# A change to a kernel

A Trainium2 kernel in raw Bass. Each change is traced through the code before it is run; then its result is given, and at the end why.

## The inputs

From the reference program:

~~~python
D_MODEL = 1024
BATCH = 1
SEQ = 1024
DEPTH = 1
DEC_BATCH = 8
DEC_SEQ = 1
PAST_LEN = 8192
PAGE_SIZE = 128
HGRN_HEADS = 8
HGRN_DK = 128
HGRN_F = HGRN_HEADS * HGRN_DK
HGRN_DV = D_MODEL // HGRN_HEADS
HGRN_V = HGRN_HEADS * HGRN_DV
HGRN_CHUNK = 64
LRU_WIDTH = D_MODEL
LRU_BLOCKS = 8
LRU_BW = LRU_WIDTH // LRU_BLOCKS
LRU_C = 8.0
CONV_W = 4
D_FF = 2816
EPS = 1e-6
IN_SPLITS = (HGRN_F, HGRN_F, HGRN_V, HGRN_V, LRU_WIDTH, LRU_WIDTH, D_MODEL, D_MODEL)
IN_WIDTH = HGRN_F * 2 + HGRN_V * 2 + LRU_WIDTH * 2 + D_MODEL * 2
kernel_name = "hgrn2_rglru_gated_macaron_step"
_drawn_inputs = setup_inputs
def setup_inputs(seed: int = 0) -> dict:
    key = jax.random.key(seed)
    ks = jax.random.split(key, 32)
    f32 = jnp.float32
    nrm = lambda k, shape, s: (jax.random.normal(k, shape, f32) * s)
    gain = lambda k, shape: 1.0 + 0.05 * jax.random.normal(k, shape, f32)
    u = jax.random.uniform(ks[20], (DEPTH, LRU_WIDTH), f32, 0.9, 0.999)
    sl = u ** (1.0 / LRU_C)
    lam = jnp.log(sl) - jnp.log1p(-sl)
    return {
        "x_prompt": nrm(ks[0], (BATCH, SEQ, D_MODEL), 1.0),
        "x_sample": nrm(ks[1], (DEC_BATCH, DEC_SEQ, D_MODEL), 1.0),
        "state_hgrn": nrm(ks[2], (DEPTH, DEC_BATCH, HGRN_HEADS, HGRN_DK, HGRN_DV), 0.5),
        "state_lru": nrm(ks[3], (DEPTH, DEC_BATCH, LRU_WIDTH), 0.5),
        "state_conv": nrm(ks[4], (DEPTH, DEC_BATCH, CONV_W - 1, LRU_WIDTH), 1.0),
        "ffn1_norm": gain(ks[5], (DEPTH, D_MODEL)),
        "ffn1_w_gate": nrm(ks[6], (DEPTH, D_MODEL, D_FF), D_MODEL ** -0.5),
        "ffn1_w_up": nrm(ks[7], (DEPTH, D_MODEL, D_FF), D_MODEL ** -0.5),
        "ffn1_w_down": nrm(ks[8], (DEPTH, D_FF, D_MODEL), D_FF ** -0.5),
        "mix_norm": gain(ks[9], (DEPTH, D_MODEL)),
        "w_in": nrm(ks[10], (DEPTH, D_MODEL, IN_WIDTH), D_MODEL ** -0.5),
        "hgrn_lower_bounds": nrm(ks[11], (DEPTH + 1, HGRN_F), 0.1),
        "hgrn_out_norm": gain(ks[12], (DEPTH, HGRN_V)),
        "conv_w": nrm(ks[13], (DEPTH, CONV_W, LRU_WIDTH), CONV_W ** -0.5),
        "conv_b": nrm(ks[14], (DEPTH, LRU_WIDTH), 0.01),
        "lru_w_a": nrm(ks[15], (DEPTH, LRU_BLOCKS, LRU_BW, LRU_BW), LRU_BW ** -0.5),
        "lru_b_a": nrm(ks[16], (DEPTH, LRU_WIDTH), 0.01),
        "lru_w_x": nrm(ks[17], (DEPTH, LRU_BLOCKS, LRU_BW, LRU_BW), LRU_BW ** -0.5),
        "lru_b_x": nrm(ks[18], (DEPTH, LRU_WIDTH), 0.01),
        "lru_lambda": lam,
        "w_a_up": nrm(ks[21], (DEPTH, HGRN_V, D_MODEL), HGRN_V ** -0.5),
        "w_b_up": nrm(ks[22], (DEPTH, LRU_WIDTH, D_MODEL), LRU_WIDTH ** -0.5),
        "w_out": nrm(ks[23], (DEPTH, D_MODEL, D_MODEL), D_MODEL ** -0.5),
        "ffn2_norm": gain(ks[24], (DEPTH, D_MODEL)),
        "ffn2_w_gate": nrm(ks[25], (DEPTH, D_MODEL, D_FF), D_MODEL ** -0.5),
        "ffn2_w_up": nrm(ks[26], (DEPTH, D_MODEL, D_FF), D_MODEL ** -0.5),
        "ffn2_w_down": nrm(ks[27], (DEPTH, D_FF, D_MODEL), D_FF ** -0.5),
        "final_norm": gain(ks[28], (D_MODEL,)),
    }
def setup_inputs(seed=0):
    import zlib
    import numpy as np
    out = dict(_drawn_inputs(seed))
    spreads = {}
    factors = {'hgrn_out_norm': 3.738, 'lru_b_a': 22.194, 'lru_b_x': 8.0, 'ffn2_norm': 3.013}
    for name, (base, spread) in spreads.items():
        noise = np.random.default_rng([zlib.crc32(name.encode()), seed]).standard_normal(out[name].shape)
        drawn = base * np.exp(spread * noise) if base else spread * noise
        out[name] = __import__('jax').numpy.asarray(drawn.astype(out[name].dtype))
    for name, factor in factors.items():
        out[name] = (out[name] * factor).astype(out[name].dtype)
    return out
~~~

## The kernel

This version passes the check below. Parts that the changes do not touch are left out, as marked.

~~~python
from contextlib import ExitStack
import concourse.bass as bass
from concourse import mybir
ALU = mybir.AluOpType
ACT = mybir.ActivationFunctionType
F32 = mybir.dt.float32
F32R = mybir.dt.float32r
BF16 = mybir.dt.bfloat16
U8 = mybir.dt.uint8
P = 128
D = 1024
KT = D // P
SEQ = 1024
DEC = 8
T = SEQ + DEC
NT = 3
TG = T // NT
FT = 2816 // P
PAIRS = FT // 2
HEADS = 8
# ... lines 21 to 27 left out
SLAB_A = SLAB_FFN1 + FFN_SLABS
SLAB_MA = SLAB_A + 4 * HEADS
SLAB_B = SLAB_MA + 2 * KT
SLAB_MB = SLAB_B + 2 * KT
SLAB_OUT = SLAB_MB + 2 * KT
SLAB_FFN2 = SLAB_OUT + KT
# ... lines 34 to 39 left out
def tg(t):
    return slice(t * TG, (t + 1) * TG)
def wait(eng, sem, value):
    if not (isinstance(value, int) and value <= 0):
        eng.wait_ge(sem, value)
# ... lines 45 to 47 left out
class Slab:
    def __init__(self, first, per, i, c):
        self.number = i * per + (first + c)
        self.pair = i * (per // 2) + (first + c) // 2
        self.buf = (first + c) % 2
# ... lines 53 to 56 left out
def split_hi(act, k, slab, slot):
    act.wait_ge(k.slab_loaded[slab.buf], slab.pair * 16 + 16)
    act.activation(k.w_hi[slot][:, :], k.raw[slab.buf][:, :], ACT.Copy).then_inc(k.slab_hi, 1)
def split_lo(dve, k, slab, slot):
    dve.wait_ge(k.slab_hi, slab.number + 1)
    dve.tensor_tensor(k.w_lo[slot][:, :], k.raw[slab.buf][:, :], k.w_hi[slot][:, :].bitcast(F32),
                      ALU.subtract).then_inc(k.slab_ready, 1)
# ... lines 64 to 71 left out
def product(pe, k, out, slot, hi, lo, cols, tiles=range(KT)):
    for m in tiles:
        last = three(pe, out, weight(k, slot, m), (hi[:, m, cols], lo[:, m, cols]), m == 0, m == KT - 1)
    return last
# ... lines 76 to 81 left out
def norm_rstd(act, k, s, t):
    act.wait_ge(s.mean_ready, t + 1)
    act.activation(k.rstd[:, tg(t)], k.bank[s.bank][:, 0:TG], ACT.Ln, bias=k.eps[:, 0:1]).then_inc(s.ln, 1)
    act.wait_ge(s.ln, t + 1)
    act.activation(k.rstd[:, tg(t)], k.rstd[:, tg(t)], ACT.Exp, scale=-0.5).then_inc(s.rstd_ready, 1)
def norm_hi(act, k, s, t, m):
# ... lines 88 to 110 stand in the diff
def norm_first_scalar(act, k, s):
    for t in range(NT):
        for m in range(KT):
            norm_square(act, k, s, t, m)
        if t:
            norm_rstd(act, k, s, t - 1)
            for m in range(KT):
                norm_hi(act, k, s, t - 1, m)
# ... lines 119 to 123 left out
def norm_low(eng, k, s, t, m):
    eng.wait_ge(s.h_hi, t * KT + m + 1)
    eng.tensor_tensor(k.h_lo[:, m, tg(t)], k.htmp[m % 4][:, :], k.h_hi[:, m, tg(t)].bitcast(F32),
                      ALU.subtract).then_inc(s.h_lo_pool if on_pool(t, m) else s.h_lo, 1)
# ... lines 128 to 154 left out
def norm_apply(dve, k, s, t, m):
    if m == 0:
        dve.wait_ge(s.rstd_ready, t + 1)
    if s.final:
        dve.scalar_tensor_tensor(k.y[:, m, tg(t)], k.x[:, m, tg(t)], k.vec[:, s.gain, m:m + 1],
                                 k.rstd[:, tg(t)], ALU.mult, ALU.mult).then_inc(s.h_ready, 1)
        return
    n = KT * t + m
    if n >= 4:
        dve.wait_ge(s.h_hi, n - 3)
        former = divmod(n - 4, KT)
        if on_pool(*former):
            dve.wait_ge(s.h_lo_pool, lows(*former, True))
        else:
            dve.wait_ge(s.h_lo, lows(*former, False))
    dve.scalar_tensor_tensor(k.htmp[m % 4][:, :], k.x[:, m, tg(t)], k.vec[:, s.gain, m:m + 1],
                             k.rstd[:, tg(t)], ALU.mult, ALU.mult).then_inc(s.h_ready, 1)
    if m and not on_pool(t, m - 1):
        norm_low(dve, k, s, t, m - 1)
    if m == KT - 1 and not on_pool(t, m):
        norm_low(dve, k, s, t, m)
def norm_first_vector(dve, k, s):
    for t in range(NT):
        split_lo(dve, k, Slab(0, 2, 0, t), t)
        for m in range(KT):
# ... lines 180 to 188 stand in the diff
def ffn_slot(s, c):
    return (c + s.shift) % 6
def ffn_tensor(pe, k, s):
    def unit(i, f, t, which):
        u = i * 6 + (3 * f + t)
        slot = ffn_slot(s, 2 * f + (which == "up"))
        if which == "gate":
            wait(pe, s.gate_used, u - 1)
            bank, ready = k.bank[(3 * f + t) % 2], s.gate_ready
        else:
            wait(pe, s.hidden, u - 1)
            bank, ready = k.bank[2 + (3 * f + t) % 2], s.up_ready
        product(pe, k, bank[:, 0:TG], slot, k.h_hi, k.h_lo, tg(t)).then_inc(ready, 1)
    def group(i, first=False, last=False):
# ... lines 203 to 231 left out
    group(0, first=True)
# ... lines 233 to 235 left out
def ffn_scalar(act, k, s):
# ... lines 237 to 246 left out
    def high(i, f, t):
        act.wait_ge(s.hidden, i * 6 + (3 * f + t + 1))
        act.activation(k.hid_hi[:, f, tg(t)], k.hid[(3 * f + t) % 2][:, :], ACT.Copy).then_inc(s.hidden_hi, 1)
    def group(i, first=False, last=False):
# ... lines 251 to 273 left out
    group(0, first=True)
# ... lines 275 to 294 left out
    def group(i, first=False, last=False):
# ... lines 296 to 323 left out
    group(0, first=True)
# ... lines 325 to 327 left out
UNITS = 12
V_UNIT = 6
G_UNIT = 9
def f_or_q(u, core):
    return (u // 3, u % 3) if core else (u % 2, u // 2)
def branch_a(engine, body):
    body(0, True, False)
    body(1, True, True)
# ... lines 336 to 341 stand in the diff
        wait(pe, s.kt_used, h * 9 + n)
        pe.transpose(k.bank[4][:, 0:P], k.ke[:, tok], k.ident[:, :]).then_inc(s.kt_ready, 1)
        wait(pe, s.sc_used, h * 8 + n)
        pe.matmul(k.bank[5][:, 0:P], k.ke[:, tok], k.qe[:, tok], start=True, stop=True).then_inc(s.sc_ready, 1)
    def updates(h, n):
        pe.wait_ge(s.kt_used, h * 9 + (n + 1))
        wait(pe, s.u_used, h * 16 + 2 * n)
# ... lines 349 to 352 left out
    def output(h, n):
        pe.wait_ge(s.state, h * 17 + (2 * n + 2))
        pe.wait_ge(s.sc_used, h * 8 + (n + 1))
        wait(pe, s.o_used, h * 9 + n)
# ... lines 357 to 363 left out
    def slot(h, n):
# ... lines 365 to 368 left out
        if n == 0:
            pe.wait_ge(s.ke_ready, h * 1 + 1)
            pe.wait_ge(s.qe_ready, h * 1 + 1)
# ... lines 372 to 384 left out
        if n == 11:
            pe.wait_ge(s.ss_new, h * 8 + 8)
            pe.wait_ge(s.o_used, h * 9 + 8)
            for b in range(DEC):
# ... lines 389 to 399 stand in the diff
        if core:
            pe.wait_ge(s.ln, (j - 1) * 3 + 3)
        for n in range(TILES + 1):
            rows = min(P, T - n * P)
            last = pe.transpose(k.bank[(6, 7, 4)[n // 4]][0:rows, (n % 4) * P:(n % 4 + 1) * P],
                                k.f[:, n * P:n * P + rows], k.ident[:, :])
            if n in (3, 7, 8):
                last.then_inc(s.vt_ready, 1)
    def iteration(j, proj, core):
        h = j - 1
        def free(c):
            wait(pe, s.unit_used, j * UNITS + (c - 2))
            return k.bank[c % 3]
        for half in range(12):
            u = half // 2
            if proj:
                c, t = f_or_q(u, core)
                if half % 2 == 0:
                    if t == 0:
                        pe.wait_ge(k.slab_ready, Slab(SLAB_A, 4, j, c).number + 1)
                    if not core and c == 0:
                        norm_ready(pe, s.norm, t)
                    bank = free(u)
                last = product(pe, k, bank[:, 0:TG], c, k.h_hi, k.h_lo, tg(t),
                               range(4 * (half % 2), 4 * (half % 2) + 4))
                if half % 2:
# ... lines 426 to 431 stand in the diff
            pe.wait_ge(k.slab_ready, Slab(SLAB_A, 4, j, 2).number + 1)
        for c in range(3):
            if proj:
# ... lines 435 to 441 stand in the diff
            pe.wait_ge(k.slab_ready, Slab(SLAB_A, 4, j, 3).number + 1)
            for t in range(NT):
                bank = free(G_UNIT + t)
                product(pe, k, bank[:, 0:TG], 3, k.h_hi, k.h_lo, tg(t)).then_inc(s.unit_ready, 1)
                if t == 0:
                    turn(j, core)
    branch_a(pe, iteration)
def a_scalar(act, k, s):
    def slot(h, n):
# ... lines 451 to 458 left out
        if n < 9:
# ... lines 460 to 463 left out
            act.activation(k.kt[n % 2][0:rows, :], k.bank[4][0:rows, 0:P], ACT.Copy).then_inc(s.kt_used, 1)
    def iteration(j, proj, core):
        h = j - 1
        for half in range(12):
            u = half // 2
            if proj and half % 2:
                act.wait_ge(s.unit_ready, j * UNITS + (u + 1))
                c, t = f_or_q(u, core)
                if c == 0:
                    act.activation(k.f[:, tg(t)], k.bank[u % 3][:, 0:TG], ACT.Sigmoid).then_inc(s.unit_used, 1)
                else:
                    wait(act, s.qe_ready, j * 1)
# ... lines 476 to 481 stand in the diff
            act.wait_ge(s.o_used, h * 9 + 9)
            wait(act, s.scaled, h * 1)
            act.activation(k.sq[:, :], k.qe[:, :], ACT.Square).then_inc(s.squared, 1)
        if proj:
            act.wait_ge(s.f_ready, j * 1 + 1)
            act.activation(k.b[:, :], k.f[:, 0:SEQ], ACT.Ln).then_inc(s.logf, 1)
# ... lines 488 to 494 stand in the diff
            act.activation(k.b[:, :], k.b[:, :], ACT.Exp).then_inc(s.exp_plus, 1)
        if core:
            act.wait_ge(s.ln, h * 3 + 3)
            act.activation(k.sq[:, :], k.sq[:, :], ACT.Exp, scale=-0.5).then_inc(s.rstd, 1)
        if proj:
            act.wait_ge(s.ke_ready, j * 1 + 1)
        for c in range(3):
            if proj:
                act.wait_ge(s.unit_ready, j * UNITS + (V_UNIT + c + 1))
                act.activation(k.f[:, tg(c)], k.bank[c][:, 0:TG], ACT.Copy).then_inc(s.unit_used, 1)
            if core and c == 1:
# ... lines 506 to 508 left out
                act.activation(k.o_hi[:, bass.ds(h, 1), :].rearrange("p a t -> p (a t)"), k.qe[:, :],
                               ACT.Copy).then_inc(s.out_hi, 1)
        if proj:
            split_hi(act, k, Slab(SLAB_A, 4, j, 6), 2)
            for t in range(NT):
                act.wait_ge(s.unit_ready, j * UNITS + (G_UNIT + t + 1))
                wait(act, s.gated, j * 1)
                act.activation(k.sg[:, tg(t)], k.bank[t][:, 0:TG], ACT.Silu).then_inc(s.unit_used, 1)
                if t == 0:
                    for n, bank in enumerate((6, 7, 4)):
                        act.wait_ge(s.vt_ready, j * 3 + (n + 1))
                        rows, tiles = (P, 4) if n < 2 else (DEC, 1)
# ... lines 521 to 524 left out
def a_vector(dve, k, s):
    def slot(h, n):
# ... lines 527 to 541 left out
        if n in (8, 9):
# ... lines 543 to 545 left out
            dve.tensor_tensor(k.vm[0:DEC, :, :], k.v[0:DEC, 8:9, :].to_broadcast((DEC, 4, P)),
                              k.ident[0:DEC, 4 * q:4 * q + 4].unsqueeze(2).to_broadcast((DEC, 4, P)),
                              ALU.mult).then_inc(s.vm_ready, 1)
        if n in (9, 10):
# ... lines 550 to 552 left out
            for b in range(4 * q, 4 * q + 4):
                dve.scalar_tensor_tensor(k.ss[:, b, :], k.ss[:, b, :], k.el[:, 16 + b:17 + b],
                                         k.bank[6 + q][:, (b % 4) * P:(b % 4 + 1) * P],
                                         ALU.mult, ALU.add).then_inc(s.ss_new, 1)
        if n == 11:
            dve.wait_ge(s.o_ready, h * 9 + 9)
            dve.tensor_copy(k.qe[:, SEQ:T], k.bank[3][:, 0:DEC]).then_inc(s.o_used, 1)
            wait(dve, s.pstate_stored, h * 16)
            dve.wait_ge(s.state, h * 17 + 17)
            dve.tensor_copy(k.s_out[:, :], k.s[0][:, :]).then_inc(s.pstate_ready, 1)
    def iteration(j, proj, core):
        h = j - 1
# ... lines 565 to 575 stand in the diff
            dve.tensor_copy(k.el[:, 16:24], k.f[:, SEQ:T]).then_inc(s.el_s, 1)
            dve.wait_ge(s.logf, j * 1 + 1)
            dve.tensor_tensor_scan(k.b[:, :], k.reset[:, :], k.b[:, :], 0.0, ALU.mult, ALU.add).then_inc(s.cum, 1)
            dve.wait_ge(s.el_s, j * 1 + 1)
            dve.tensor_scalar(k.f[:, :], k.f[:, :], -1.0, 1.0, ALU.mult, ALU.add).then_inc(s.key, 1)
# ... lines 581 to 583 left out
            dve.tensor_tensor(k.ke[:, 0:SEQ], k.ke[:, 0:SEQ], k.f[:, 0:SEQ], ALU.mult).then_inc(s.ke_ready, 1)
            dve.wait_ge(s.exp_plus, j * 1 + 1)
            dve.tensor_copy(k.el[:, 0:16], k.b[:, CHUNK - 1:SEQ:CHUNK]).then_inc(s.el_p, 1)
        if core:
# ... lines 588 to 592 left out
            dve.tensor_tensor(o, o, k.sg[:, :], ALU.mult).then_inc(s.gated, 1)
# ... lines 594 to 620 left out
def a_states(sp, k, s, store, load):
    if store is not None:
        sp.wait_ge(s.ss_new, store * 8 + 8)
        sp.wait_ge(s.o_ready, store * 9 + 9)
        sp.dma_start(k.hgrn_s[bass.ds(store, 1)].rearrange("a p c -> p (a c)"),
                     k.ss[:, :, :].rearrange("p b d -> p (b d)")).then_inc(s.ss_stored, 16)
        sp.wait_ge(s.pstate_ready, store * 1 + 1)
        sp.dma_start(k.hgrn_p[bass.ds(store, 1)].rearrange("a p c -> p (a c)"), k.s_out[:, :])\
            .then_inc(s.pstate_stored, 16)
        sp.wait_ge(s.ss_stored, store * 16 + 16)
# ... lines 631 to 701 stand in the diff
    with engine.Fori(1, KT // 2) as i:
        body(i * 2, 0, i, True)
        body(i * 2 + 1, 1, i, True)
def b_tensor(pe, k, s):
    def gates(j, p, t):
        if t == 0:
            pe.wait_ge(s.conv, j * 8 + 8)
            pe.wait_ge(s.blocks_ready, j * 1 + 1)
        wait(pe, s.gates_used, j * 6 + (2 if t == 2 else 0))
# ... lines 711 to 713 left out
    def block(j, p, i, before):
        for c in range(2):
            pe.wait_ge(k.slab_ready, Slab(SLAB_B, 4, i, 2 * p + c).number + 1)
            for t in range(NT):
                wait(pe, s.unit_used, j * 6 + (3 * c + t - 2))
                product(pe, k, k.bank[t][:, 0:TG], 2 * p + c, k.h_hi, k.h_lo, tg(t)).then_inc(s.unit_ready, 1)
                if before and c == 0:
                    gates(j - 1, 1 - p, t)
# ... lines 722 to 728 stand in the diff
        pool.tensor_copy(k.lw[p][:, :, :], k.lru_w[:, :, bass.ds(j, 1), :].rearrange("p a b d -> p (a b) d"))\
            .then_inc(s.blocks_ready, 1)
# ... lines 731 to 733 left out
    with pool.Fori(1, KT // 2) as i:
        block(i * 2, 0)
        block(i * 2 + 1, 1)
def b_scalar(act, k, s):
    def gates(j, t):
        for c, (dst, bias) in enumerate(((k.rb, BA), (k.ib, BX))):
            wait_apart(act, s.gates_ready, j * 6 + (2 * t + c + 1), s.act_passed)
            act.activation(dst[:, tg(t)], k.bank[3 + 2 * c + t % 2][:, 0:TG], ACT.Sigmoid,
                           bias=k.vec[:, bias, bass.ds(j, 1)]).then_inc(s.gates_used, 1)
    def decay(j):
        wait_apart(act, s.gates_used, j * 6 + 6, s.act_passed)
        act.activation(k.tb[:, :], k.rb[:, :], ACT.Tanh, scale=k.par[:, 2, bass.ds(j, 1)]).then_inc(s.decay, 1)
        act.activation(k.rb[:, :], k.rb[:, :], ACT.Exp, scale=k.par[:, 3, bass.ds(j, 1)]).then_inc(s.decay, 1)
# ... lines 747 to 755 stand in the diff
    def block(j, p, i, before):
        for t in range(NT):
            act.wait_ge(s.unit_ready, j * 6 + (t + 1))
            wait(act, s.conv, j * 8)
            act.activation(k.xr[:, 3 + t * TG:3 + (t + 1) * TG], k.bank[t][:, 0:TG], ACT.Copy).then_inc(s.unit_used, 1)
            if before:
                gates(j - 1, t)
        split_hi(act, k, Slab(SLAB_B, 4, i, 4 + 2 * p), 2 * p)
        if before:
            decay(j - 1)
        for t in range(NT):
            act.wait_ge(s.unit_ready, j * 6 + (3 + t + 1))
# ... lines 768 to 781 stand in the diff
        dve.tensor_tensor(k.ib[:, :], k.ib[:, :], k.xc[:, :], ALU.mult).then_inc(s.gated_in, 1)
    def mult2(j):
        dve.wait_ge(s.decay, j * 3 + 3)
        dve.scalar_tensor_tensor(k.tb[:, :], k.z[:, :], 1.0, k.tb[:, :], ALU.add, ALU.mult).then_inc(s.mult2, 1)
    def tail(j, p):
        one = bass.ds(j, 1)
        dve.wait_ge(s.mult, j * 1 + 1)
        dve.wait_ge(s.gated_in, j * 1 + 1)
        dve.tensor_tensor(k.ib[:, :], k.ib[:, :], k.tb[:, :], ALU.mult).then_inc(s.driven, 1)
        dve.wait_ge(s.driven, j * 1 + 1)
        dve.tensor_tensor_scan(k.tb[:, 0:SEQ], k.rb[:, 0:SEQ], k.ib[:, 0:SEQ], 0.0, ALU.mult, ALU.add)\
            .then_inc(s.states, 1)
        dve.tensor_tensor(k.tb[:, SEQ:T], k.rb[:, SEQ:T], k.h0[:, one, :].rearrange("p a b -> p (a b)"), ALU.mult)\
            .then_inc(s.states, 1)
        dve.wait_ge(s.states, j * 5 + 2)
        dve.tensor_tensor(k.tb[:, SEQ:T], k.tb[:, SEQ:T], k.ib[:, SEQ:T], ALU.add).then_inc(s.states, 1)
        dve.wait_ge(s.states, j * 5 + 3)
        dve.tensor_copy(k.lru_out[:, one, 0:1].rearrange("p a b -> p (a b)"), k.tb[:, SEQ - 1:SEQ]).then_inc(s.states, 1)
        dve.tensor_copy(k.lru_out[:, one, 1:9].rearrange("p a b -> p (a b)"), k.tb[:, SEQ:T]).then_inc(s.states, 1)
        dve.tensor_tensor(k.z[:, :], k.tb[:, :], k.yb[p][:, :], ALU.mult).then_inc(s.ob_ready, 1)
        dve.wait_ge(s.out_hi, j * 1 + 1)
        dve.tensor_tensor(k.o_lo[:, one, :].rearrange("p a t -> p (a t)"), k.z[:, :],
                          k.o_hi[:, one, :].rearrange("p a t -> p (a t)").bitcast(F32), ALU.subtract)\
            .then_inc(s.out_lo, 1)
    def block(j, p, i, before):
# ... lines 807 to 817 left out
        dve.tensor_scalar(k.xc[:, SEQ:T], old(0), w[0], k.vec[:, CB, one], ALU.mult, ALU.add).then_inc(s.conv, 1)
        for n in range(1, 4):
# ... lines 820 to 822 left out
            dve.scalar_tensor_tensor(k.xc[:, SEQ:T], old(n) if n < 3 else k.xr[:, SEQ + 3:T + 3], w[n],
                                     k.xc[:, SEQ:T], ALU.mult, ALU.add).then_inc(s.conv, 1)
# ... lines 825 to 833 left out
        split_lo(dve, k, Slab(SLAB_B, 4, i, 5 + 2 * p), 2 * p + 1)
        if before:
            tail(j - 1, 1 - p)
    s.memory_free(dve)
# ... lines 838 to 882 stand in the diff
            first = 3 * (n - (OUT_UNITS - 4))
            for tile in range(first, first + 3):
                norm_apply(dve, k, s.next_norm, tile // KT, tile % KT)
    for tile in range(12, 2 * KT):
        norm_apply(dve, k, s.next_norm, tile // KT, tile % KT)
    for c in (2, 3):
        split_lo(dve, k, Slab(SLAB_FFN2, 6, 0, c), c - 2)
    for m in range(KT):
        norm_apply(dve, k, s.next_norm, 2, m)
def out_tensor(pe, k, s):
    for n in range(OUT_UNITS):
# ... lines 894 to 900 stand in the diff
            norm_mean(pe, k, s.next_norm, (n - 17) // 4)
def params_scalar(act, k, s):
# ... lines 903 to 905 left out
def params_vector(dve, k, s):
# ... lines 907 to 914 left out
    dve.memset(k.eps[:, :], EPS).then_inc(s.eps, 1)
# ... lines 916 to 937 left out
def build(nc, x_t, w_slabs, lru_w, vec, state_hgrn, state_lru, state_conv, consts,
          y_out, hgrn_p, hgrn_s, lru_out, conv_p, conv_s):
    k = Names(w_slabs=w_slabs, state_hgrn=state_hgrn, hgrn_p=hgrn_p, hgrn_s=hgrn_s)
    k.x_dram = nc.dram_tensor("x_kept", (P, KT * T), F32, kind="Internal").ap()
    k.m_dram = nc.dram_tensor("m_kept", (KT, P, T), F32, kind="Internal").ap()
    x_t = x_t.rearrange("(m p) t -> p m t", p=P)
    y_out = y_out.rearrange("(m p) t -> p m t", p=P)
    class Region:
        def __init__(self, start, end):
            self.at, self.end = start, end
        def put(self, name, shape, dtype):
            size = {F32: 4, F32R: 4, BF16: 2, U8: 1}[dtype]
            for n in shape[1:]:
                size *= n
            t = nc.alloc_sbuf_tensor_at(name, list(shape), dtype, offset=self.at)
            self.at += (size + 31) // 32 * 32
            assert self.at <= self.end, (name, self.at, self.end)
            return t
# ... lines 956 to 960 left out
    k.eps = fixed.put("eps", [P, 1], F32)
    k.consts = fixed.put("consts", [P, 4, P], F32)
    k.ident, k.ones_d, k.ones_h = (k.consts[:, n, :] for n in range(3))
# ... lines 964 to 971 left out
    k.h_hi = acts.put("h_hi", [P, KT, T], F32R)
    k.h_lo = acts.put("h_lo", [P, KT, T], F32R)
# ... lines 974 to 976 left out
    k.o_hi = outs.put("o_hi", [P, KT, T], F32R)
    k.o_lo = outs.put("o_lo", [P, KT, T], F32R)
# ... lines 979 to 985 left out
    for n in range(6):
        if n == 4:
            work = ring.at
        k.w_hi.append(ring.put(f"w_hi{n}", [P, KT * P], F32R))
        k.w_lo.append(ring.put(f"w_lo{n}", [P, KT * P], F32R))
    end = 229344
# ... lines 992 to 1011 left out
    k.kt = [r.put(f"kt{n}", [P, P], F32) for n in range(2)]
    k.sc = [r.put(f"sc{n}", [P, P], F32) for n in range(2)]
# ... lines 1014 to 1020 stand in the diff
    k.tb = r.put("tb", [P, T], F32)
    k.ib = r.put("ib", [P, T], F32)
    k.xr = r.put("xr", [P, T + 3], F32)
# ... lines 1024 to 1035 stand in the diff
            return ctx.enter_context(nc.semaphore(name))
        def stage(prefix, names, **fields):
            s = Names(**fields)
            for name in names.split():
                s[name] = sem(f"{prefix}_{name}")
            return s
        k.slab_loaded = [sem("slab_loaded0"), sem("slab_loaded1")]
        for name in ("slab_hi", "slab_ready", "x_spilled", "vec_loaded", "consts_loaded", "lru_w_loaded",
                     "states_loaded", "reset_ready", "par_ready", "stored"):
            k[name] = sem(name)
        x_loaded = [sem(f"x_loaded{t}") for t in range(NT)]
        NORM = "squared added mean_ready ln rstd_ready h_ready h_hi h_lo h_lo_pool"
        FFN = "gate_ready gate_used up_ready hidden hidden_hi hidden_lo down_ready down_used"
        par = stage("par", "arg exp eps")
        n1 = stage("n1", NORM, gain=G1, spill=False, final=False, bank=7)
        nm = stage("nm", NORM, gain=GMIX, spill=True, final=False, bank=3)
        f1 = stage("f1", FFN, first=SLAB_FFN1, next_slabs=4, shift=0, norm=n1, next_norm=nm)
        a = stage("a", "unit_ready unit_used kt_ready kt_used sc_ready sc_used u_ready u_used state o_ready "
                  "o_used ss_new ss_loaded ss_stored pstate_ready pstate_stored vm_ready squared mean_ready ln "
                  "rstd scaled gated out_hi out_lo f_ready logf cum key exp_minus exp_plus el_s el_p ke_s "
# ... lines 1056 to 1069 stand in the diff
            eng.wait_ge(o.unit_used, 1 + (NT * m + t if m < KT // 2 else OUT_UNITS // 2 + 4 * t + m - KT // 2))
        n1.x_ready = lambda eng, t, m: eng.wait_ge(x_loaded[t], 16)
        nm.x_ready = lambda eng, t, m: eng.wait_ge(f1.down_used, (PAIRS - 1) * 24 + 8 * t + m + 1)
        n2.x_ready = out_done
# ... lines 1074 to 1081 stand in the diff
            pe.wait_ge(ma.gate_used, 3 * KT)
            pe.wait_ge(ma.up_used, 3 * KT)
        def b_memory(eng):
            for n in range(2):
# ... lines 1086 to 1099 stand in the diff
            sp.dma_start(k.vec[:, :, :], vec).then_inc(k.vec_loaded, 16)
            sp.dma_start(k.consts[:, :, :], consts).then_inc(k.consts_loaded, 16)
            for n in range(2):
# ... lines 1103 to 1105 left out
            with sp.Fori(1, FFN_SLABS // 2) as i:
# ... lines 1107 to 1133 left out
            for t in range(NT):
                sp.wait_ge(n3.h_ready, (t + 1) * KT)
                sp.dma_start(y_out[:, :, tg(t)], k.y[:, :, tg(t)]).then_inc(k.stored, 16)
            sp.wait_ge(k.stored, 16 * (3 + NT))
            sp.wait_ge(a.ss_stored, 16 * HEADS)
            sp.wait_ge(a.pstate_stored, 16 * HEADS)
        @block.scalar
        def _(act):
            for t in range(NT):
                act.dma_start(k.x[:, :, tg(t)], x_t[:, :, tg(t)]).then_inc(x_loaded[t], 16)
            params_scalar(act, k, par)
            act.wait_ge(par.eps, 1)
            norm_first_scalar(act, k, n1)
            ffn_scalar(act, k, f1)
            a_scalar(act, k, a)
            merge_scalar(act, k, ma)
# ... lines 1150 to 1159 stand in the diff
            norm_first_vector(dve, k, n1)
            ffn_vector(dve, k, f1)
            dve.wait_ge(k.reset_ready, 2)
# ... lines 1163 to 1200 left out
def kernel(**inputs):
# ... lines 1202 to 1205 left out
    def ffn_slabs(n):
        gate, up = (slabs_of_columns(a[f"ffn{n}_w_{w}"][0]) for w in ("gate", "up"))
        down = a[f"ffn{n}_w_down"][0].reshape(FT, P, D)
        order = []
        for i in range(PAIRS):
            for f in (2 * i, 2 * i + 1):
                order += [gate[f], up[f]]
            order += [down[2 * i], down[2 * i + 1]]
        return order
    w_in = slabs_of_columns(a["w_in"][0])
    q, f, v, g, xr, yr, ga, gb = (w_in[KT * n:KT * (n + 1)] for n in range(8))
    order = ffn_slabs(1)
# ... lines 1218 to 1230 stand in the diff
               a["conv_b"][0], *a["conv_w"][0], a["lru_b_a"][0], a["lru_b_x"][0], a["lru_lambda"][0],
               a["hgrn_lower_bounds"][0], a["hgrn_lower_bounds"][1]]
    chunk_of = np.arange(P) // CHUNK
    causal = (chunk_of[:, None] == chunk_of[None, :]) & (np.arange(P)[:, None] <= np.arange(P)[None, :])
    arrays = {
        "x_t": np.ascontiguousarray(np.concatenate([a["x_prompt"][0], a["x_sample"][:, 0]]).T),
        "w_slabs": np.stack(order),
        "lru_w": np.ascontiguousarray(np.stack([a["lru_w_a"][0], a["lru_w_x"][0]]).transpose(2, 0, 1, 3)),
# ... lines 1239 to 1266 left out
~~~

## The check

Each version is built for the chip and then run in the instruction-level simulator with its race detector on. The run must end, and the outputs must be finite and agree with the reference within bounds. A version can fail by a data race, a semaphore race, a deadlock, NaN or inf, wrong values, a read of memory that it has not written, or a refusal by the build. The simulator fills memory that was never written with NaN and refuses most reads of bytes that still belong to an earlier tile.

## Change 1, to the kernel above

~~~diff
--- before.py
+++ after.py
@@ -88,23 +88,27 @@
     if not s.final:
         act.wait_ge(s.h_ready, t * KT + m + 1)
         act.activation(k.h_hi[:, m, tg(t)], k.htmp[m % 4][:, :], ACT.Copy).then_inc(s.h_hi, 1)
-def norm_behind_scalar(act, k, s, splits=lambda: None):
+def norm_behind_scalar(act, k, s, early=False):
     for m in range(KT):
         norm_square(act, k, s, 0, m)
     for m in range(KT):
         norm_square(act, k, s, 1, m)
-        if m == 5:
+        if m == 3:
             norm_rstd(act, k, s, 0)
+    norm_hi(act, k, s, 0, 0)
     for m in range(KT):
-        norm_hi(act, k, s, 0, m)
+        if m + 1 < KT:
+            norm_hi(act, k, s, 0, m + 1)
+        if early and m == KT - 2:
+            norm_rstd(act, k, s, 1)
         norm_square(act, k, s, 2, m)
-        if m == 5:
-            norm_rstd(act, k, s, 1)
     if s.spill:
         act.dma_start(k.x_dram, k.x[:, :, :].rearrange("p m t -> p (m t)")).then_inc(k.x_spilled, 16)
+    if not early:
+        norm_rstd(act, k, s, 1)
     for m in range(KT):
         norm_hi(act, k, s, 1, m)
-    splits()
+def norm_last_scalar(act, k, s):
     norm_rstd(act, k, s, 2)
     for m in range(KT):
         norm_hi(act, k, s, 2, m)
@@ -180,9 +184,11 @@
             norm_apply(dve, k, s, t, m)
     split_lo(dve, k, Slab(0, 2, 0, 3), 3)
 def norm_behind_vector(dve, k, s, add):
+    norm_apply(dve, k, s, 0, 0)
     for m in range(KT):
+        if m + 1 < KT:
+            norm_apply(dve, k, s, 0, m + 1)
         add(m)
-        norm_apply(dve, k, s, 0, m)
     for t in (1, 2):
         for m in range(KT):
             norm_apply(dve, k, s, t, m)
@@ -336,6 +342,8 @@
     with engine.Fori(2, HEADS) as j:
         body(j, True, True)
     body(HEADS, False, True)
+def mean_banks(proj):
+    return (3, 4, 5) if proj else (6, 7, 0)
 def a_tensor(pe, k, s):
     def keys(h, n):
         tok = slice(n * P, (n + 1) * P)
@@ -389,11 +397,11 @@
                 last = pe.matmul(k.bank[3][:, b:b + 1], k.ss[:, b, :], k.qe[:, SEQ + b:SEQ + b + 1],
                                  start=True, stop=True)
             last.then_inc(s.o_ready, 1)
-    def means(h):
+    def means(h, banks):
         pe.wait_ge(s.squared, h * 1 + 1)
         pe.wait_ge(s.kt_used, h * 9 + 9)
         for t in range(NT):
-            pe.matmul(k.bank[3 + t][:, 0:TG], k.ones_h[:, :], k.sq[:, tg(t)], start=True, stop=True)\
+            pe.matmul(k.bank[banks[t]][:, 0:TG], k.ones_h[:, :], k.sq[:, tg(t)], start=True, stop=True)\
                 .then_inc(s.mean_ready, 1)
     def turn(j, core):
         pe.wait_ge(s.unit_used, j * UNITS + (V_UNIT + 3))
@@ -426,6 +434,8 @@
                     last.then_inc(s.unit_ready, 1)
                 if not core and half == 1:
                     norm_mean(pe, k, s.norm, 2)
+            if not proj:
+                merge_gate_tensor(pe, k, s.merge, 0, u // 3, u % 3, half % 2)
             if core:
                 slot(h, half)
         if proj:
@@ -435,7 +445,9 @@
                 bank = free(V_UNIT + c)
                 product(pe, k, bank[:, 0:TG], 2, k.h_hi, k.h_lo, tg(c), range(0, 4))
             if core and c == 0:
-                means(h)
+                if not proj:
+                    pe.wait_ge(s.merge.gate_used, 4)
+                means(h, mean_banks(proj))
             if proj:
                 product(pe, k, bank[:, 0:TG], 2, k.h_hi, k.h_lo, tg(c), range(4, 8)).then_inc(s.unit_ready, 1)
         if proj:
@@ -476,6 +488,12 @@
                     act.activation(k.q[:, tg(t)], k.bank[u % 3][:, 0:TG], ACT.Silu).then_inc(s.unit_used, 1)
                 if t == 2:
                     split_hi(act, k, Slab(SLAB_A, 4, j, 4 + c), c)
+                if not core and u == 0:
+                    norm_last_scalar(act, k, s.norm)
+            if not proj and half % 2:
+                if half == 1:
+                    act.wait_ge(s.qe_ready, HEADS)
+                merge_sigmoid(act, k, s.merge, 0, u // 3, u % 3)
             if core:
                 slot(h, half)
         if core:
@@ -488,7 +506,8 @@
         if core:
             for t in range(NT):
                 act.wait_ge(s.mean_ready, h * 3 + (t + 1))
-                act.activation(k.sq[:, tg(t)], k.bank[3 + t][:, 0:TG], ACT.Ln, bias=k.eps[:, 0:1]).then_inc(s.ln, 1)
+                act.activation(k.sq[:, tg(t)], k.bank[mean_banks(proj)[t]][:, 0:TG], ACT.Ln,
+                               bias=k.eps[:, 0:1]).then_inc(s.ln, 1)
         if proj:
             act.wait_ge(s.cum, j * 1 + 1)
             act.activation(k.ke[:, 0:SEQ], k.b[:, :], ACT.Exp, scale=-1.0).then_inc(s.exp_minus, 1)
@@ -565,11 +584,15 @@
         for half in range(12):
             if core:
                 slot(h, half)
+            if not proj and half == 5:
+                split_lo(dve, k, Slab(SLAB_MA, 4, 0, 4), 0)
             if proj and half == 5:
                 split_lo(dve, k, Slab(SLAB_A, 4, j, 4), 0)
                 dve.wait_ge(s.unit_used, j * UNITS + (3 if core else 5))
                 dve.tensor_scalar(k.f[:, :], k.f[:, :], k.par[:, 1, bass.ds(j, 1)], k.par[:, 0, bass.ds(j, 1)],
                                   ALU.mult, ALU.add).then_inc(s.f_ready, 1)
+        if not proj:
+            split_lo(dve, k, Slab(SLAB_MA, 4, 0, 5), 1)
         if proj:
             split_lo(dve, k, Slab(SLAB_A, 4, j, 5), 1)
             dve.wait_ge(s.f_ready, j * 1 + 1)
@@ -631,71 +654,124 @@
     if load is not None:
         sp.dma_start(k.ss[:, :, :].rearrange("p b d -> p (b d)"),
                      k.state_hgrn[bass.ds(load, 1)].rearrange("a p c -> p (a c)")).then_inc(s.ss_loaded, 16)
+PAIRS_M = KT // 2
+def merge_gate_tensor(pe, k, s, i, p, t, half):
+    if half == 0:
+        if t == 0:
+            pe.wait_ge(k.slab_ready, Slab(s.first, 4, i, p).number + 1)
+        if isinstance(i, int) and i == 0 and p == 0:
+            s.bank_free(pe, t)
+        else:
+            pe.wait_ge(s.gate_used, i * 6 + (3 * p + t - 2))
+    last = product(pe, k, k.bank[t][:, 0:TG], p, k.h_hi, k.h_lo, tg(t), range(4 * half, 4 * half + 4))
+    if half:
+        last.then_inc(s.gate_ready, 1)
+def merge_sigmoid(act, k, s, i, p, t):
+    u = i * 6 + (3 * p + t)
+    act.wait_ge(s.gate_ready, u + 1)
+    wait(act, s.up_used, u - 5)
+    act.activation(s.sgt[:, p, tg(t)], k.bank[t][:, 0:TG], ACT.Sigmoid).then_inc(s.gate_used, 1)
+    if t == 2:
+        split_hi(act, k, Slab(s.first, 4, i, 4 + p), p)
 def merge_tensor(pe, k, s):
-    def pair(i):
+    def pair(i, gates=True):
+        if gates:
+            for u in range(6):
+                for half in range(2):
+                    merge_gate_tensor(pe, k, s, i, u // 3, u % 3, half)
         for p in range(2):
-            for c, (hi, lo) in enumerate(((k.h_hi, k.h_lo), (k.o_hi, k.o_lo))):
-                slot = 2 * p + c
-                pe.wait_ge(k.slab_ready, Slab(s.first, 4, i, slot).number + 1)
+            pe.wait_ge(k.slab_ready, Slab(s.first, 4, i, 2 + p).number + 1)
+            apart = isinstance(i, int) and i == 0 and p == 0
+            for t in range(NT):
+                if not apart:
+                    pe.wait_ge(s.up_used, i * 6 + (3 * p + t - 2))
+                last = product(pe, k, k.bank[3 + t][:, 0:TG], 2 + p, k.o_hi, k.o_lo, tg(t),
+                               range(KT - 1) if apart else range(KT))
+                if not apart:
+                    last.then_inc(s.up_ready, 1)
+            if apart:
+                s.branch_done(pe)
                 for t in range(NT):
-                    wait(pe, (s.gate_used, s.up_used)[c], i * 6 + (3 * p + t - 2))
-                    if isinstance(i, int) and p == 0 and c == 1 and t == 0:
-                        s.branch_done(pe)
-                    product(pe, k, k.bank[3 * c + t][:, 0:TG], slot, hi, lo, tg(t))\
-                        .then_inc((s.gate_ready, s.up_ready)[c], 1)
-    s.banks_free(pe)
-    pair(0)
-    with pe.Fori(1, KT // 2) as i:
+                    product(pe, k, k.bank[3 + t][:, 0:TG], 2 + p, k.o_hi, k.o_lo, tg(t),
+                            range(KT - 1, KT)).then_inc(s.up_ready, 1)
+    pair(0, gates=False)
+    with pe.Fori(1, PAIRS_M) as i:
         pair(i)
 def merge_scalar(act, k, s):
-    def store(j, buf):
-        act.wait_ge(s.up_used, j * 3 + 3)
-        act.dma_start(k.m_dram[bass.ds(j, 1)].rearrange("a p t -> p (a t)"), k.mt[buf][:, :])\
-            .then_inc(s.stored[buf], 16)
-    def pair(i):
-        first = isinstance(i, int)
+    def pair(i, gates=True, last=False):
+        if gates:
+            for u in range(6):
+                merge_sigmoid(act, k, s, i, u // 3, u % 3)
         for p in range(2):
-            for t in range(NT):
-                u = i * 6 + (3 * p + t)
-                act.wait_ge(s.gate_ready, u + 1)
-                wait(act, s.multiplied, u - 2)
-                act.activation(s.sgt[:, tg(t)], k.bank[t][:, 0:TG], ACT.Sigmoid).then_inc(s.gate_used, 1)
-            split_hi(act, k, Slab(s.first, 4, i, 4 + 2 * p), 2 * p)
-            if s.spill and not (first and p == 0):
-                store(i * 2 + (p - 1), 1 - p)
+            if last:
+                for m in range(3 * p, 3 * p + 3):
+                    m_high(act, k, s.out, m)
+            if last and p:
+                m_high(act, k, s.out, KT - 2)
+                for t in range(NT):
+                    m_high(act, k, s.out, KT - 1, t)
             act.wait_ge(s.up_ready, i * 6 + 3 * (p + 1))
-            split_hi(act, k, Slab(s.first, 4, i, 5 + 2 * p), 2 * p + 1)
-    pair(0)
-    with act.Fori(1, KT // 2) as i:
+            if last and p:
+                for n in range(2):
+                    act.dma_start(k.x[:, 4 * n:4 * n + 4, :].rearrange("p m t -> p (m t)"),
+                                  k.x_dram[:, 4 * n * T:4 * (n + 1) * T]).then_inc(s.out.x_loaded[n], 16)
+            split_hi(act, k, Slab(s.first, 4, i, 6 + p), 2 + p)
+            if s.spill:
+                act.wait_ge(s.up_used, i * 6 + 3 * (p + 1))
+                act.dma_start(k.m_dram[bass.ds(i * 2 + p, 1)].rearrange("a p t -> p (a t)"), k.mt[p][:, :])\
+                    .then_inc(s.stored[p], 16)
+    pair(0, gates=False)
+    with act.Fori(1, PAIRS_M - 1) as i:
         pair(i)
-    if s.spill:
-        store(KT - 1, 1)
+    pair(PAIRS_M - 1, last=not s.spill)
 def merge_vector(dve, k, s):
-    def pair(i):
+    def pair(i, gates=True, last=False):
+        if gates:
+            for p in range(2):
+                split_lo(dve, k, Slab(s.first, 4, i, 4 + p), p)
         for p in range(2):
-            split_lo(dve, k, Slab(s.first, 4, i, 4 + 2 * p), 2 * p)
+            if last:
+                for m in range(3 * p, 3 * p + 3):
+                    m_low(dve, k, s.out, m)
+            if last and p:
+                m_low(dve, k, s.out, KT - 2)
+            if s.spill:
+                wait(dve, s.stored[p], i * 16)
+            if not s.spill and not gates:
+                dve.wait_ge(s.m_loaded[p], 16)
             for t in range(NT):
                 u = i * 6 + (3 * p + t)
                 dve.wait_ge(s.up_ready, u + 1)
                 dve.wait_ge(s.gate_used, u + 1)
-                if s.spill:
-                    if t == 0:
-                        wait(dve, s.stored[p], i * 16)
-                    dve.tensor_tensor(k.mt[p][:, tg(t)], s.sgt[:, tg(t)], k.bank[3 + t][:, 0:TG], ALU.mult)\
-                        .then_inc(s.up_used, 1)
-                else:
-                    dve.tensor_tensor(k.mtb[:, tg(t)], s.sgt[:, tg(t)], k.bank[3 + t][:, 0:TG], ALU.mult)\
-                        .then_inc(s.up_used, 1)
+                to = k.mt[p] if s.spill else k.mtb
+                dve.tensor_tensor(to[:, tg(t)], s.sgt[:, p, tg(t)], k.bank[3 + t][:, 0:TG], ALU.mult)\
+                    .then_inc(s.up_used, 1)
+                if not s.spill:
                     dve.wait_ge(s.up_used, u + 1)
                     at = (slice(None), bass.ds(i * 2 + p, 1), tg(t))
                     m = k.m[at].rearrange("p a t -> p (a t)")
                     dve.tensor_tensor(m, m, k.mtb[:, tg(t)], ALU.add).then_inc(s.m_ready, 1)
-            split_lo(dve, k, Slab(s.first, 4, i, 5 + 2 * p), 2 * p + 1)
+                if last and p:
+                    m_low(dve, k, s.out, KT - 1, t)
+            split_lo(dve, k, Slab(s.first, 4, i, 6 + p), 2 + p)
+    pair(0, gates=False)
     if not s.spill:
-        dve.wait_ge(s.m_loaded, 16 * KT)
-    pair(0)
-    with dve.Fori(1, KT // 2) as i:
+        for tile in range(2, KT):
+            dve.wait_ge(s.m_loaded[tile], 16)
+    with dve.Fori(1, PAIRS_M - 1) as i:
         pair(i)
+    pair(PAIRS_M - 1, last=not s.spill)
+def m_part(m, t):
+    return (slice(None), m, slice(None) if t is None else tg(t)), m + (t or 0) + 1
+def m_high(act, k, s, m, t=None):
+    at, count = m_part(m, t)
+    act.wait_ge(s.merge.gate_ready, 3 * KT)
+    act.wait_ge(s.merge.m_ready, 3 * m + (3 if t is None else t + 1))
+    act.activation(k.h_hi[at], k.m[at], ACT.Copy).then_inc(s.m_hi, 1)
+def m_low(dve, k, s, m, t=None):
+    at, count = m_part(m, t)
+    dve.wait_ge(s.m_hi, count)
+    dve.tensor_tensor(k.h_lo[at], k.m[at], k.h_hi[at].bitcast(F32), ALU.subtract).then_inc(s.m_lo, 1)
 def branch_b(engine, body):
     body(0, 0, 0, False)
     body(1, 1, 0, True)
@@ -722,7 +798,13 @@
     s.banks_free(pe)
     branch_b(pe, block)
     for t in range(NT):
+        for half in range(2):
+            merge_gate_tensor(pe, k, s.merge, 0, 0, t, half)
         gates(KT - 1, 1, t)
+    for t in range(NT):
+        for half in range(2):
+            merge_gate_tensor(pe, k, s.merge, 0, 1, t, half)
+    pe.wait_ge(s.gates_used, 6 * KT)
 def b_gpsimd(pool, k, s):
     def block(j, p):
         wait(pool, s.gates_ready, j * 6 - 6)
@@ -747,9 +829,10 @@
         act.wait_ge(s.decay, j * 3 + 2)
         wait(act, s.out_lo, j * 1)
         act.activation(k.z[:, :], k.rb[:, :], ACT.Square).then_inc(s.decay, 1)
-    def tail(j):
+    def root(j):
         act.wait_ge(s.mult2, j * 1 + 1)
         act.activation(k.tb[:, :], k.tb[:, :], ACT.Sqrt).then_inc(s.mult, 1)
+    def high(j):
         wait_apart(act, s.ob_ready, j * 1 + 1, s.act_passed)
         act.activation(k.o_hi[:, bass.ds(j, 1), :].rearrange("p a t -> p (a t)"), k.z[:, :], ACT.Copy)\
             .then_inc(s.out_hi, 1)
@@ -768,14 +851,20 @@
             act.activation(k.yb[p][:, tg(t)], k.bank[t][:, 0:TG], ACT.Gelu_apprx_tanh).then_inc(s.unit_used, 1)
         split_hi(act, k, Slab(SLAB_B, 4, i, 5 + 2 * p), 2 * p + 1)
         if before:
-            tail(j - 1)
+            root(j - 1)
+            high(j - 1)
     s.memory_free(act)
     act.wait_ge(k.par_ready, 1)
     branch_b(act, block)
+    act.wait_ge(s.blocks_ready, KT)
     for t in range(NT):
+        merge_sigmoid(act, k, s.merge, 0, 0, t)
         gates(KT - 1, t)
     decay(KT - 1)
-    tail(KT - 1)
+    root(KT - 1)
+    for t in range(NT):
+        merge_sigmoid(act, k, s.merge, 0, 1, t)
+    high(KT - 1)
 def b_vector(dve, k, s):
     def gated(j):
         dve.wait_ge(s.gates_used, j * 6 + 6)
@@ -838,45 +927,40 @@
     dve.memset(k.xr[:, 0:3], 0.0).then_inc(s.pad, 1)
     dve.wait_ge(s.pad, 1)
     branch_b(dve, block)
+    split_lo(dve, k, Slab(SLAB_MB, 4, 0, 4), 0)
     gated(KT - 1)
     mult2(KT - 1)
     tail(KT - 1, 1)
+    split_lo(dve, k, Slab(SLAB_MB, 4, 0, 5), 1)
 OUT_UNITS = NT * KT
+M_PARTS = KT - 1 + NT
 def out_unit(n):
     return (n // NT, n % NT) if n < OUT_UNITS // 2 else (KT // 2 + n % 4, (n - OUT_UNITS // 2) // 4)
 def out_scalar(act, k, s):
-    act.wait_ge(s.merge.up_ready, 3 * KT)
-    act.dma_start(k.x[:, :, :].rearrange("p m t -> p (m t)"), k.x_dram).then_inc(s.x_loaded, 16)
-    act.wait_ge(s.merge.m_ready, 3 * KT)
-    for t in range(NT):
-        act.activation(k.h_hi[:, :, tg(t)], k.m[:, :, tg(t)], ACT.Copy).then_inc(s.m_hi, 1)
     for c in range(KT // 2):
         act.wait_ge(s.unit_ready, 3 * c + 3)
         split_hi(act, k, Slab(SLAB_OUT, 4, 1, c), c)
-    act.wait_ge(s.m_lo, NT)
+    act.wait_ge(s.m_lo, M_PARTS)
     for c in (0, 1):
         split_hi(act, k, Slab(SLAB_FFN2, 6, 0, c), 4 + c)
-    def splits():
-        act.wait_ge(s.unit_ready, OUT_UNITS)
-        for c in (2, 3):
-            split_hi(act, k, Slab(SLAB_FFN2, 6, 0, c), c - 2)
-    norm_behind_scalar(act, k, s.next_norm, splits)
+    norm_behind_scalar(act, k, s.next_norm, early=True)
+    act.wait_ge(s.unit_ready, OUT_UNITS)
+    for c in (2, 3):
+        split_hi(act, k, Slab(SLAB_FFN2, 6, 0, c), c - 2)
+    norm_last_scalar(act, k, s.next_norm)
 def out_vector(dve, k, s):
     def add(n):
         c, t = out_unit(n)
         dve.wait_ge(s.unit_ready, n + 1)
         dve.tensor_tensor(k.x[:, c, tg(t)], k.x[:, c, tg(t)], k.bank[n % 3][:, 0:TG], ALU.add).then_inc(s.unit_used, 1)
-    for t in range(NT):
-        dve.wait_ge(s.m_hi, t + 1)
-        dve.tensor_tensor(k.h_lo[:, :, tg(t)], k.m[:, :, tg(t)], k.h_hi[:, :, tg(t)].bitcast(F32), ALU.subtract)\
-            .then_inc(s.m_lo, 1)
-    dve.wait_ge(s.x_loaded, 16)
+    dve.wait_ge(s.x_loaded[0], 16)
     for n in range(OUT_UNITS // 2):
         add(n)
         if n % NT == 2:
             split_lo(dve, k, Slab(SLAB_OUT, 4, 1, n // NT), n // NT)
     for c in (0, 1):
         split_lo(dve, k, Slab(SLAB_FFN2, 6, 0, c), 4 + c)
+    dve.wait_ge(s.x_loaded[1], 16)
     for n in range(OUT_UNITS // 2, OUT_UNITS):
         add(n)
         if n >= OUT_UNITS - 4:
@@ -894,7 +978,7 @@
         c, t = out_unit(n)
         pe.wait_ge(k.slab_ready, SLAB_OUT + c + 1)
         if c == 0:
-            pe.wait_ge(s.m_lo, t + 1)
+            pe.wait_ge(s.m_lo, KT + t)
         wait(pe, s.unit_used, n - 2)
         product(pe, k, k.bank[n % 3][:, 0:TG], c % 4, k.h_hi, k.h_lo, tg(t)).then_inc(s.unit_ready, 1)
         if n in (17, 21):
@@ -1014,7 +1098,7 @@
     k.ue = [r.put(f"ue{n}", [P, 2, P], F32) for n in range(2)]
     k.sq = r.put("sq", [P, T], F32)
     r = Region(work, end)
-    k.sgt_a = r.put("sgt_a", [P, T], F32)
+    k.sgt_a = r.put("sgt_a", [P, 2, T], F32)
     k.mt = [r.put(f"mt{n}", [P, T], F32) for n in range(2)]
     r = Region(work, end)
     k.rb = r.put("rb", [P, T], F32)
@@ -1024,12 +1108,14 @@
     k.xc = r.put("xc", [P, T], F32)
     k.yb = [r.put(f"yb{n}", [P, T], F32) for n in range(2)]
     k.z = r.put("z", [P, T], F32)
-    k.lru_w = r.put("lru_w", [P, 2, KT, P], F32)
     k.lw = [r.put(f"lw{n}", [P, 2, P], F32) for n in range(2)]
-    r = Region(work, end)
+    tail = end - 2 * T * 4
+    assert r.at <= tail
+    k.lru_w = Region(end - 2 * KT * P * 4, end).put("lru_w", [P, 2, KT, P], F32)
+    r = Region(work, tail)
     k.m = r.put("m", [P, KT, T], F32)
-    k.sgt_b = r.put("sgt_b", [P, T], F32)
     k.mtb = r.put("mtb", [P, T], F32)
+    k.sgt_b = Region(tail, end).put("sgt_b", [P, 2, T], F32)
     with ExitStack() as ctx:
         k.bank = [ctx.enter_context(nc.psum_tensor(f"bank{n}", [P, 512], F32)) for n in range(8)]
         def sem(name):
@@ -1056,14 +1142,14 @@
                   "ke_ready qe_s qe_ready vt_ready v_ready zeroed act_passed dve_passed", norm=nm)
         ma = stage("ma", "gate_ready gate_used up_ready up_used", first=SLAB_MA, spill=True,
                    stored=[sem("ma_stored0"), sem("ma_stored1")])
-        ma.multiplied = ma.up_used
         b = stage("b", "unit_ready unit_used conv kept blocks_ready gates_ready gates_used decay mult2 mult "
                   "gated_in driven states ob_ready out_hi out_lo pad act_passed")
         mb = stage("mb", "gate_ready gate_used up_ready up_used m_ready", first=SLAB_MB, spill=False,
-                   m_loaded=sem("m_loaded"))
-        mb.multiplied = mb.up_used
+                   m_loaded=[sem(f"m_loaded{tile}") for tile in range(KT)])
         n2 = stage("n2", NORM, gain=G2, spill=False, final=False, bank=7)
-        o = stage("o", "x_loaded m_hi m_lo unit_ready unit_used", merge=mb, next_norm=n2)
+        o = stage("o", "m_hi m_lo unit_ready unit_used", merge=mb, next_norm=n2,
+                  x_loaded=[sem("o_x_loaded0"), sem("o_x_loaded1")])
+        a.merge, b.merge, mb.out = ma, mb, o
         n3 = stage("n3", NORM, gain=GFIN, spill=False, final=True, bank=3)
         f2 = stage("f2", FFN, first=SLAB_FFN2, next_slabs=0, shift=4, norm=n2, next_norm=n3)
         def out_done(eng, t, m):
@@ -1074,8 +1160,8 @@
         f1.banks_read = lambda pe: None
         f2.banks_read = lambda pe: pe.wait_ge(o.unit_used, OUT_UNITS)
         n3.x_ready = lambda eng, t, m: eng.wait_ge(f2.down_used, (PAIRS - 1) * 24 + 8 * t + m + 1)
-        def ma_banks(pe):
-            pe.wait_ge(a.unit_used, UNITS * HEADS)
+        def ma_banks(pe, t):
+            pe.wait_ge(a.unit_used, UNITS * HEADS - 2 + t)
         def ma_branch(pe):
             pe.wait_ge(a.out_lo, HEADS)
         def b_banks(pe):
@@ -1086,14 +1172,13 @@
                 eng.wait_ge(ma.stored[n], 16 * KT // 2)
             eng.wait_ge(a.ss_stored, 16 * HEADS)
             eng.wait_ge(a.pstate_stored, 16 * HEADS)
-        def mb_banks(pe):
-            pe.wait_ge(b.unit_used, 6 * KT)
-            pe.wait_ge(b.gates_used, 6 * KT)
+        def mb_banks(pe, t):
+            pe.wait_ge(b.unit_used, 6 * KT - 2 + t)
         def mb_branch(pe):
             pe.wait_ge(b.out_lo, KT)
-        ma.banks_free, ma.branch_done, ma.sgt = ma_banks, ma_branch, k.sgt_a
+        ma.bank_free, ma.branch_done, ma.sgt = ma_banks, ma_branch, k.sgt_a
         b.banks_free, b.memory_free = b_banks, b_memory
-        mb.banks_free, mb.branch_done, mb.sgt = mb_banks, mb_branch, k.sgt_b
+        mb.bank_free, mb.branch_done, mb.sgt = mb_banks, mb_branch, k.sgt_b
         block = ctx.enter_context(nc.Block())
         @block.sync
         def _(sp):
@@ -1150,10 +1235,11 @@
             b_scalar(act, k, b)
             act.wait_ge(b.out_lo, KT)
             for m in range(KT):
-                act.dma_start(k.m[:, m, :], k.m_dram[m]).then_inc(mb.m_loaded, 16)
+                act.dma_start(k.m[:, m, :], k.m_dram[m]).then_inc(mb.m_loaded[m], 16)
             merge_scalar(act, k, mb)
             out_scalar(act, k, o)
             ffn_scalar(act, k, f2)
+            norm_last_scalar(act, k, n3)
         @block.vector
         def _(dve):
             params_vector(dve, k, par)
@@ -1218,13 +1304,13 @@
     for j in range(HEADS):
         order += [f[j], q[j], v[j], g[j]]
     up = slabs_of_columns(a["w_a_up"][0])
-    for j in range(KT):
-        order += [ga[j], up[j]]
+    for j in range(0, KT, 2):
+        order += [ga[j], ga[j + 1], up[j], up[j + 1]]
     for j in range(KT):
         order += [xr[j], yr[j]]
     up = slabs_of_columns(a["w_b_up"][0])
-    for j in range(KT):
-        order += [gb[j], up[j]]
+    for j in range(0, KT, 2):
+        order += [gb[j], gb[j + 1], up[j], up[j + 1]]
     order += list(slabs_of_columns(a["w_out"][0]))
     order += ffn_slabs(2)
     vectors = [a["ffn1_norm"][0], a["mix_norm"][0], a["ffn2_norm"][0], a["final_norm"], a["hgrn_out_norm"][0],
~~~

### Trace

1. The hunks in order.
- `norm_behind_scalar`, `norm_last_scalar`, `norm_behind_vector`: reorder `rstd`, `htmp`, `h_hi` work; the third group's scalar part moves out.
- `a_tensor`, `a_scalar`, `a_vector`: in the last body (j=8) the first merge gates run in banks 0-2; the means move to banks 6, 7, 0; slabs MA4 and MA5 are split there.
- Merge functions: slab order becomes gate, gate, up, up; `sgt` becomes `[P, 2, T]`; the first up products split into tiles 0-6 and tile 7.
- `m_high`, `m_low`: the split of `k.m` moves into the last merge pair; `m_hi` and `m_lo` are recounted.
- `b_tensor`, `b_scalar`, `b_vector`: merge gates run at the branch's tail; `tail` becomes `root` and `high`.
- `out_*`: `x_loaded` becomes two semaphores.
- Memory: `sgt_b` and `lru_w` share the end of the region. Semaphores: `m_loaded` per tile. Host: slab order.

2. Norm reorder: can Vector and Scalar block each other? Vector runs apply(0,0), apply(0,1), add(0), and so on. apply(0,7) precedes add(6), and its `norm_low(0,7)` needs `h_hi` 8. Scalar issues `norm_hi(0,7)` at m=6, before `norm_square(2,6)`, so the last needed square is (2,5), fed by add(5). In `out_vector`, n=22 applies tile 8 = (1,0), needing `rstd_ready` 2. With `early`, Scalar issues it at m=6 before `norm_square(2,6)`; the mean is issued after unit 21. At n=23, `norm_low(1,0)` needs `h_hi` 9, which follows square (2,7), fed by add(23), already issued. No cycle.

3. `norm_last_scalar` in `a_scalar` sits after unit 0's sigmoid. Tensor issues `norm_mean(…, 2)` at half 1 after that unit, needing nothing later from Scalar. No cycle. The sigmoid now writes `k.f` before group 2's norm is applied. Whether `k.f` shares bytes with `htmp`, `rstd` or `x` is in omitted lines.

4. Gates in branch A: bank t waits `UNITS * HEADS - 2 + t` = 94, 95, 96. The last head's G units have ordinals 94, 95, 96, so these match. Gate u=3 waits `gate_used` 1, the reader of bank 0. The means in bank 0 wait `gate_used` 4, which is the sigmoid of u=3, the last user of bank 0. Banks 6 and 7 hold state products; slot 11 waits `ss_new` h*8+8, so they have been read. The counts close.

5. Splits in A: `split_hi` of MA4 into slot 0 follows `gate_ready` 3, after all reads of slot 0; `split_lo` waits `slab_hi`. MA5 follows `gate_ready` 6 likewise. Whether the sync queue loads MA4 before it blocks on storing head 7 is in omitted lines. `sgt_a` is written after `qe_ready` 8; the buffers beneath it are not printed.

6. `sgt_b` over `lru_w`: `lru_w` starts at end-8192 and `sgt_b` at end-8256. `act.wait_ge(s.blocks_ready, KT)` precedes the first sigmoid, and blocks_ready 8 is the pool's copy for j=7, the only printed reader. The space from `work` to `end` cannot be formed; the new need is 33024+4128+8256 = 45408 bytes.

7. Merge counts. `wait(act, s.up_used, u - 5)`: u=6 waits 1, the reader of `sgt[0, t=0]`. Up bank p=1, t=0 waits up_used 1. The host order `ga[j], ga[j+1], up[j], up[j+1]` agrees with slots p and 2+p. `M_PARTS` = 7+3 = 10; `m_part` gives counts 1..7 for tiles 0-6, then 8, 9, 10. The out product for t waits `m_lo` = KT+t = 8, 9, 10. `h_hi` is overwritten only after `gate_ready` 24. `x_loaded[0]` covers tiles 0-3 for units 0-11 and `[1]` covers the rest. These close.

8. The split up product. Before the change, `s.branch_done(pe)` came before any read of `o_hi` or `o_lo`. Now
`product(..., 2 + p, k.o_hi, k.o_lo, tg(t), range(KT - 1) if apart else range(KT))` runs first, reading tiles 0..6, and `s.branch_done(pe)` precedes only tile 7. What orders the writes of tile 6 before that read?
For A: `o_lo` tile 6 is written by Vector in body j=7. Tensor in body j=8 waits `s.state` 7*17+2 and upward, produced by Vector's head-7 work issued after it; Vector's queue is strict FIFO by the Trainium skill's PSUM page. `o_hi` tile 6 likewise precedes `kt_used` for head 7. A closes.

9. For B: Vector's block(7) ends
`split_lo(dve, k, Slab(SLAB_B, 4, i, 5 + 2 * p), 2 * p + 1)` and then `tail(j - 1, 1 - p)`, that is tail(6). tail(6) waits `out_hi` 7, then writes `k.o_lo[:, 6]` and increments `out_lo` to 7. The question is which Tensor wait before the up product implies that write.
With i=3, p=1 the slabs 6 and 7 of `Slab(SLAB_B,4,3,…)` are MB2 and MB3. Tensor's `slab_ready` wait for slot 2 is MB2, split before tail(6). It orders nothing here.

10. Remaining Tensor waits after branch B. Merge gates p=0: MB0 and `unit_used` 46-48. gates(7): `conv` 64, written in block(7) before tail(6), `blocks_ready` 8 from the pool, and `gates_used`. Merge gates p=1: MB1 and `gate_used` 1, 2, 3. Last, `pe.wait_ge(s.gates_used, 6 * KT)` = 48.
`gate_used` 1-3 and `gates_used` 48 come from Scalar after block(7), whose last act is high(6). high(6) waits `ob_ready` 7, incremented just before `dve.wait_ge(s.out_hi, j * 1 + 1)`. So Scalar is ordered after the write of `z` and `o_hi` tile 6, but not after the `o_lo` write, which itself waits for Scalar.

11. Could Scalar pick up a later Vector increment before `gates_used` 48? It runs merge_sigmoid(0,0,t) and gates(7,t). `up_used` u-5 is negative and skipped. MB4's `split_hi` waits for a load; reuse of its raw buffer needs MB2's split at most, before tail(6). root(7) waits `mult2` 8, which would imply `out_lo` 7, but it comes after the gates, and Tensor does not wait for p=1's sigmoids. The p=1 split, MB5, is later too.

12. Nothing printed orders Vector's write of `k.o_lo[:, 6]` before Tensor's read at m=6. The several products between may make the write land first, but distance is not order. The old `out_lo` wait for the whole branch covered this; the new one comes after the read.

13. Forecast: counts, banks and slots close, while the early up product in branch B reads `o_lo` tile 6 with no wait chain to its writer. A race detector should report that pair on any schedule. Less certain are the unprinted sync order for MA4 and the unprinted overlaps. A data race is expected first.

Verdict before the run: it fails with a data race (chance of passing: 27 in 100).

### Result

The version failed with a data race.

~~~text
RaceCondition: Single-core race (core 0)
READ(o_lo_65) without proper synchronization with prior op WRITE(o_lo_65) which is DVE instruction #1278, but this READ is only synchronized with DVE instructions through #1277.
Prior Instruction I-4151 : DVE TensorTensor out=[dt.float32r@o_lo_65_set:R[DVE_tmp_4158][[8256, 128], [1, 1032]]] in=[dt.float32@z_129_set:[[1032, 128], [1, 1032]], dt.float32@o_hi_64_set:R[DVE_tmp_4156][[8256, 128], [1, 1032]]] op=AluOpType.subtract  update:S[b_out_lo]++1
Current Instruction I-9807 :  PE Matmult out=[dt.float32@bank3_set:[[512, 128], [1, 344]]] in=[dt.float32r@o_lo_65_set+6192:[[8256, 128], [1, 344]], dt.float32r@w_hi2_75_set+768:[[1024, 128], [1, 128]]] start_tensor_calc=False stop_tensor_calc=False tile_size=(128, 128) tile_position=(0, 0) 
~~~

## Trying a fix

Steps 9 to 12 found it: the DVE subtract that increments `b_out_lo` writes `o_lo`, and the PE read at +6192 (6 * 1032, tile 6) lacks a wait for it. Tensor needs `out_lo` 7 before branch B's first up product.

~~~diff
--- before.py
+++ after.py
@@ -806,4 +806,5 @@
             merge_gate_tensor(pe, k, s.merge, 0, 1, t, half)
     pe.wait_ge(s.gates_used, 6 * KT)
+    pe.wait_ge(s.out_lo, KT - 1)
 def b_gpsimd(pool, k, s):
     def block(j, p):
~~~

`out_lo` 7 is tail(6)'s write, which follows `out_hi` 7, so tiles 0 to 6 of both halves are covered; `branch_done` still covers tile 7. tail(6) needs only earlier Tensor work, so no cycle arises. The uncounted eighth increment follows `out_hi` 8, hence Scalar's `decay(7)` and its wait for `out_lo` 7. Branch A already ran past this point. The remaining risk is a fault in the last merge pair, the output stage or the second feed-forward, hidden so far. Chance of passing: 83 in 100.

The patched version passed the check.

The run confirms that the added wait closes the reported pair without a deadlock; the patched version was not run on a chip. It cures the fault: `out_lo` 7 is raised by the tile 6 write itself. The early tiles keep their place ahead of tile 7's wait, so no part of the change is given up. Branch A got no such wait; there the order still rests on left-out lines, and `a.out_lo` would be the count to wait on.

## Why change 1 failed

Engines order each other only through semaphores, and unsynced access to the same memory is a real hazard, as the Trainium skill's architecture page puts it. A wait that reaches a writer's engine covers that engine only up to the increment it observed. Before the change, the wait for `out_lo` 8 stood ahead of every `o_lo` read in the merge. A chip is therefore exposed too, though the gates in between may hide it (not run).

The trace in hindsight. Steps 9 and 10 decided it, and step 11 rightly ruled out a later Vector increment that would have covered the write by chance. Step 8's closing of branch A rested on left-out lines: who raises `s.state` and where A's `o_lo` is written are not printed; the run reported no race there before the B pair. Steps 3 and 5, and step 11's raw-buffer argument, also leaned on left-out lines. The doubts about the load order of MA4 and the buffer overlaps are met by the patched version, which keeps those lines and passed.

To carry over. When a change moves some reads ahead of a branch-wide wait, check for each tile read early that the waits before the read lead, directly or through other engines' waits, to the last write of that tile, and not merely to an instruction that its writer's engine issued earlier.
